# A change to a kernel

A Trainium2 kernel in raw Bass. Each change is traced through the code before it is run; then its result is given, and at the end why.

## The inputs

From the reference program:

~~~python
D_MODEL = 1024
BATCH = 1
SEQ = 512
DEPTH = 1
GRID_W = 64
CTX_LEN = 256
EPS = 1e-6
ROPE_BASE = 10000.0
RET_HEADS = 4
RET_DK = 128
RET_DV = 256
RET_CHUNK = 128
RET_QK_W = RET_HEADS * RET_DK
RET_V_W = RET_HEADS * RET_DV
DIFF_HEADS = 8
DIFF_D = 64
DIFF_QK_W = DIFF_HEADS * 2 * DIFF_D
DIFF_V_W = DIFF_HEADS * 2 * DIFF_D
Q_BLOCK = 128
IN_WIDTHS = (RET_QK_W, RET_QK_W, RET_V_W, RET_V_W, DIFF_QK_W, DIFF_QK_W, DIFF_V_W, D_MODEL, D_MODEL)
IN_COLS = 2 * RET_QK_W + 2 * RET_V_W + 2 * DIFF_QK_W + DIFF_V_W + 2 * D_MODEL
PEER_HEADS = 8
PEER_NKEYS = 128
PEER_EXPERTS = PEER_NKEYS * PEER_NKEYS
PEER_DKEY = 256
PEER_HALF = PEER_DKEY // 2
PEER_TOPK = 16
PEER_TOK_BLOCK = 128
kernel_name = 'hybrid_retention_diffattn_peer_dit_block'
_drawn_inputs = setup_inputs
def setup_inputs(seed: int = 0) -> dict:
    key = jax.random.key(seed)
    ks = jax.random.split(key, 23)
    f32 = jnp.float32
    def nrm(k, shape, s):
        return jax.random.normal(k, shape, f32) * s
    def gain(k, shape):
        return 1.0 + 0.05 * jax.random.normal(k, shape, f32)
    decay_base = -5.0 - jnp.arange(RET_HEADS, dtype=f32)
    return {
        'x': nrm(ks[0], (BATCH, SEQ, D_MODEL), 1.0),
        'c': nrm(ks[1], (BATCH, D_MODEL), 1.0),
        'ctx': nrm(ks[2], (BATCH, CTX_LEN, D_MODEL), 1.0),
        'c_ctx': nrm(ks[3], (D_MODEL,), 1.0),
        'w_mod': nrm(ks[4], (DEPTH, D_MODEL, 6 * D_MODEL), 0.5 * D_MODEL ** -0.5),
        'b_mod': nrm(ks[5], (DEPTH, 6 * D_MODEL), 0.02),
        'pre_mix_g': gain(ks[6], (DEPTH, D_MODEL)),
        'post_mix_g': gain(ks[7], (DEPTH, D_MODEL)),
        'pre_ffn_g': gain(ks[8], (DEPTH, D_MODEL)),
        'post_ffn_g': gain(ks[9], (DEPTH, D_MODEL)),
        'w_in': nrm(ks[10], (DEPTH, D_MODEL, IN_COLS), D_MODEL ** -0.5),
        'ret_decay_fwd': decay_base[None] + nrm(ks[11], (DEPTH, RET_HEADS), 0.1),
        'ret_decay_bwd': decay_base[None] + nrm(ks[12], (DEPTH, RET_HEADS), 0.1),
        'ret_gn_g': gain(ks[13], (DEPTH, RET_V_W)),
        'diff_lambda': nrm(ks[14], (DEPTH, 4, DIFF_D), 0.1),
        'diff_gn_g': gain(ks[15], (DEPTH, DIFF_V_W)),
        'w_br_ret': nrm(ks[16], (DEPTH, RET_V_W, D_MODEL), RET_V_W ** -0.5),
        'w_br_diff': nrm(ks[17], (DEPTH, DIFF_V_W, D_MODEL), DIFF_V_W ** -0.5),
        'w_out': nrm(ks[18], (DEPTH, D_MODEL, D_MODEL), D_MODEL ** -0.5),
        'peer_w_q': nrm(ks[19], (DEPTH, D_MODEL, PEER_HEADS * PEER_DKEY), D_MODEL ** -0.5),
        'peer_sub_keys': nrm(ks[20], (DEPTH, PEER_HEADS, 2, PEER_NKEYS, PEER_HALF), PEER_HALF ** -0.5),
        'peer_u': nrm(ks[21], (DEPTH, PEER_EXPERTS, D_MODEL), D_MODEL ** -0.5),
        'peer_v': nrm(ks[22], (DEPTH, PEER_EXPERTS, D_MODEL), D_MODEL ** -0.5),
    }
def setup_inputs(seed=0):
    import zlib
    import numpy as np
    out = dict(_drawn_inputs(seed))
    spreads = {}
    factors = {'post_ffn_g': 3.795}
    for name, (base, spread) in spreads.items():
        noise = np.random.default_rng([zlib.crc32(name.encode()), seed]).standard_normal(out[name].shape)
        drawn = base * np.exp(spread * noise) if base else spread * noise
        out[name] = jnp.asarray(drawn.astype(out[name].dtype))
    for name, factor in factors.items():
        out[name] = (out[name] * factor).astype(out[name].dtype)
    return out
~~~

## The kernel

This version passes the check below. Parts that the changes do not touch are left out, as marked.

~~~python
import math
from contextlib import ExitStack
import numpy as np
import concourse.bass as bass
from concourse import mybir
F32 = mybir.dt.float32
F32R = mybir.dt.float32r
U32 = mybir.dt.uint32
ACT = mybir.ActivationFunctionType
ALU = mybir.AluOpType
AX = mybir.AxisListType
P = 128
D = 1024
KT = D // P
T = 512
TC = 256
TA = T + TC
NT = T // P
NTA = TA // P
GRID_W = 64
EPS = 1e-6
LAM_INIT = 0.8 - 0.6 * math.exp(0.0)
RH, RDK, RDV = 4, 128, 256
DH, DD = 8, 64
# ... lines 25 to 31 left out
PH, PK, TOPK = 8, 128, 16
PDK = 256
USLOTS = VSLOTS = 8
NDIAG = 4
V_CREDIT = 32
LAG_W = (NT - 1) * P
M1W = 2 * NT * P - P
M2W = T + TC - P
G1 = 256
ROPE_W = 384
NEG = -3.0e38
B_MOD, PRE_MIX, POST_MIX, PRE_FFN, POST_FFN, RET_GN, DIFF_GN, NROWS = 0, 48, 56, 64, 72, 80, 88, 96
RET_BANK = (0, 1, 2, 4, 0, 1)
FILL = ((("p", 0), ("p", 1), ("t", 0)), (("p", 2), ("t", 1)),
        (("t", 2), ("m", 0), ("p", 3), ("p", 4), ("t", 3)), (("t", 4), ("p", 5), ("m", 1)))
def shape_constants():
# ... lines 48 to 51 left out
    small = np.concatenate([np.eye(P, dtype=np.float32), np.tile(np.arange(16, dtype=np.float32), (P, 1))], axis=1)
    tok = np.arange(T)
    pos = np.stack([tok // GRID_W, tok % GRID_W], axis=1).astype(np.float32)
    def table(half):
        inv = np.power(np.float32(10000.0), -(np.arange(half, dtype=np.float32) / np.float32(half))).astype(np.float32)
        ang = (pos[:, :, None] * inv).astype(np.float32)
        cos, sin = np.cos(ang), np.sin(ang)
        both = np.stack([cos, cos], axis=2).reshape(T, 4 * half)
        return [both, (-sin).reshape(T, 2 * half), sin.reshape(T, 2 * half)]
    rope = np.concatenate(table(RDK // 4) + table(DD // 4), axis=1)
    return small.astype(np.float32), dist.astype(np.float32), rope.astype(np.float32)
def build(nc, x, ctx, c_pair, w_mod, rows, w_in, decays, lam, w_br_ret, w_br_diff, w_out,
# ... lines 64 to 66 left out
    def sb(name, width, dt=F32):
        t = es.enter_context(nc.sbuf_tensor(name, [P, width], dt))
        place[name] = nc.sbuf_base - 4 * width
        return t
    def half_of(name, region, first, width):
        return nc.alloc_sbuf_tensor_at(name, [P, width], F32R, offset=place[region] + 4 * first)
    ps = es.enter_context(nc.psum_tensor("ps", [P, 8, 512], F32))
# ... lines 74 to 78 left out
    work = sb("work", 8 * D)
    tables = sb("tables", 2 * M1W + 3 * M2W + M1W)
    rope_t = sb("rope_t", NT * ROPE_W)
    small_t = sb("small_t", P + 16)
    vT = sb("vT", NROWS)
    stat = sb("stat", 672)
    ones = sb("ones", P)
    def ks(ap, k=KT):
        return ap.rearrange("p (k n) -> p k n", k=k)
    UW = KT * TA
    u_raw = ks(wring[:, 0:UW])
    u_lo, u_hi = ks(half_of("u_lo", "wring", 0, UW)[:, :]), ks(half_of("u_hi", "region_u", 0, UW)[:, :])
    GW = KT * G1
    slots = []
    for n, (region, name, first) in enumerate(((wring, "wring", UW), (wring, "wring", UW + 2 * GW), (region_o, "region_o", 0))):
        slots.append((ks(region[:, first:first + GW]), ks(half_of(f"w_lo_{n}", name, first, GW)[:, :]),
                      ks(half_of(f"w_hi_{n}", name, first + GW, GW)[:, :])))
    gate_raw = [ks(region_z[:, b * GW:(b + 1) * GW]) for b in range(2)]
    branch_raw = [ks(region_y[:, b * GW:(b + 1) * GW]) for b in range(2)]
    TW = KT * T
    branch_hi = [ks(half_of("z_hi", "region_u", 0, TW)[:, :]), ks(half_of("on_hi", "wring", 0, TW)[:, :])]
    branch_lo = [ks(half_of("z_lo", "region_z", 0, TW)[:, :]), ks(half_of("on_lo", "region_ab", TW, TW)[:, :])]
    DW, DHALF = KT * 3 * P, KT // 2 * 3 * P
    d_raw = [ks(wring[:, UW:UW + DW]), ks(tables[:, 0:DW])]
    d_lo = [ks(half_of("d_lo_0", "wring", UW, DW)[:, :]), ks(half_of("d_lo_1", "tables", 0, DW)[:, :])]
    d_hi_0 = half_of("d_hi_0", "wring", UW + DW, DW)
    d_hi = [[ks(d_hi_0[:, j * DHALF:(j + 1) * DHALF], KT // 2) for j in range(2)],
            [ks(half_of("d_hi_1a", "tables", DW, DHALF)[:, :], KT // 2),
             ks(half_of("d_hi_1b", "region_z", 0, DHALF)[:, :], KT // 2)]]
    mod_w = ks(region_z[:, DHALF:DHALF + GW])
    mod_row = region_z[0:2, DHALF + GW:DHALF + GW + 512]
    WC = [r[:, 0:KT * 512].rearrange("p (k n) -> p k n", k=KT)
          for r in (wring[:, UW:UW + KT * 512], wring[:, UW + KT * 512:], region_z, region_u)]
    ident, iota16 = small_t[:, 0:P], small_t[:, P:P + 16]
    mT = fT = region_u[:, 0:KT * T].rearrange("p (k t) -> p k t", k=KT)
    y_sb = region_y[:, 0:NT * D].rearrange("p (t n) -> p t n", t=NT)
# ... lines 115 to 121 left out
    gate = work[:, :].rearrange("p (n t c) -> p n t c", n=4, t=NT)
# ... lines 123 to 130 left out
    at = [0]
    def piece(region, n, dt=None):
        a = region[:, at[0]:at[0] + n]
        at[0] += n
        return a if dt is None else a.bitcast(dt)
# ... lines 136 to 153 left out
    mod_row1 = work[0:2, 2048:4096]
# ... lines 155 to 157 left out
    csil = piece(stat, 2 * KT).rearrange("p (k j) -> p k j", j=2)
# ... lines 159 to 205 left out
    modps = ps[:, 5, 416:512].rearrange("p (c j) -> p c j", j=2)
    made = {}
    def s(name):
        if name not in made:
            made[name] = es.enter_context(nc.semaphore(name))
        return made[name]
    stood = {}
    def stand(eng, name):
        eng.sem_inc(s("stood_" + name), 1)
    w_in_v = w_in.rearrange("(k p) n -> p k n", p=P)
    w_mod_v = w_mod.rearrange("(p k) n -> p k n", k=KT)
    br_v = [w.rearrange("(k p) n -> p k n", p=P) for w in (w_br_ret, w_br_diff, w_out)]
    w_q_v = w_q.rearrange("(k p) n -> p k n", p=P)
    x_v = x.rearrange("(t p) n -> p t n", p=P)
    ctx_v = ctx.rearrange("(t p) n -> p t n", p=P)
    out_v = out.rearrange("(t p) n -> p t n", p=P)
    C1 = 512
    block = es.enter_context(nc.Block())
    @block.sync
    def _(sp):
        def load(dst, src, name):
            return sp.dma_start(dst, src).then_inc(s(name), 16)
        load(cin, c_pair.rearrange("(p k) j -> p (k j)", k=KT), "ld_c")
        load(small_t[:, :], small, "ld_small")
        load(rowsT[0:NROWS, :], rows, "ld_rows")
        load(WC[0], w_mod_v[:, :, 0:C1], "w_mod1_0")
        load(x_in[:, 0:NT, :], x_v, "ld_x")
        load(x_in[:, NT:NTA, :], ctx_v, "ld_ctx")
        load(dec, decays.partition_broadcast(P), "ld_dec")
        load(lamb, lam.partition_broadcast(P), "ld_lam")
        for n in range(1, 4):
            load(WC[n], w_mod_v[:, :, n * C1:(n + 1) * C1], f"w_mod1_{n}")
        def ret_load(h, j):
            for dst, base, width in (((0, RQ0, RDK), (RDK, RK0, RDK)), ((0, RV0, RDV),), ((0, RG0, RDV),))[j]:
                load(slots[j][0][:, :, dst:dst + width], w_in_v[:, :, bass.ds(h * width + base, width)], f"ret_w_{j}")
        def diff_load(h, b):
            for j, base in enumerate((DQ0, DK0, DV0)):
                load(d_raw[b][:, :, j * P:(j + 1) * P], w_in_v[:, :, bass.ds(h * P + base, P)], f"diff_w_{b}")
        def mod_load(h, j):
            load(mod_w, w_mod_v[:, :, bass.ds(h * C1 + 4 * C1 + j * G1, G1)], "mod_w")
        sp.wait_ge(s("mod1_used"), 1)
        ret_load(0, 0)
        sp.wait_ge(s("mod1_used"), 2)
        ret_load(0, 1)
        load(rope_t[:, :].rearrange("p (t n) -> p t n", t=NT), rope.rearrange("(t p) n -> p t n", p=P), "ld_rope")
        load(tables[:, 0:2 * M1W + 2 * M2W], dist, "ld_dist")
        ret_load(0, 2)
        with sp.Fori(1, RH) as h:
            sp.wait_ge(s("r_proj"), 10 * h - 4)
            ret_load(h, 0)
# ... lines 256 to 264 left out
        mod_load(0, 1)
        def diff_step(h, b, ahead=True):
            sp.wait_ge(s("mod_used"), 2 * h)
            mod_load(h, 0)
            if ahead:
                sp.wait_ge(s("d_proj"), 6 * h)
                diff_load(h + 1, b)
            sp.wait_ge(s("mod_used"), 2 * h + 1)
            mod_load(h, 1)
# ... lines 274 to 277 left out
        for n in range(8):
# ... lines 279 to 282 left out
            else:
                sp.wait_ge(s("gate_split"), n - 1)
            load(gate_raw[n % 2], w_in_v[:, :, n * G1 + GR0:(n + 1) * G1 + GR0], f"gate_w_{n % 2}")
        for n in range(8):
# ... lines 287 to 297 left out
        with sp.Fori(0, PH - 1) as h:
            sp.wait_ge(s("q_proj"), 2 * h + 2 * NT)
            load(wq_t, w_q_v[:, :, bass.ds(h * PDK + PDK, PDK)], "ld_wq")
            load(keys_t, keys[bass.ds(h + 1, 1)].rearrange("o a k d -> k (o a) d"), "ld_wq")
        for t in range(NT):
            sp.wait_ge(s("y_ready"), t + 1)
            load(out_v[:, t, :], acc[:, t, :], "stored")
        sp.wait_ge(s("stored"), NT * 16)
    @block.tensor
    def _(pe):
        def product(out_ap, lhs, rhs, n=KT):
            for k in range(n):
                last = pe.matmul(out_ap, lhs(k), rhs(k), start=(k == 0), stop=(k == n - 1))
            return last
        def product3(out_ap, t, hi, lo, src=(u_hi, u_lo)):
            tile = slice(t * P, (t + 1) * P)
            for k in range(KT):
                pe.matmul(out_ap, src[0][:, k, tile], hi(k), start=(k == 0), stop=False)
                pe.matmul(out_ap, src[0][:, k, tile], lo(k), start=False, stop=False)
                last = pe.matmul(out_ap, src[1][:, k, tile], hi(k), start=False, stop=(k == KT - 1))
            return last
        def slot_product(out_ap, t, n, src=(u_hi, u_lo)):
            return product3(out_ap, t, lambda k: slots[n][2][:, k, :], lambda k: slots[n][1][:, k, :], src)
        pe.wait_ge(s("csil_ready"), 1)
        def turn_mod1(n):
            pe.wait_ge(s("mod1_row"), n + 1)
            for j in range(4):
                last = pe.transpose(modps[:, n * 4 + j, :], mod_row1[:, (4 * n + j) * P:(4 * n + j + 1) * P], ident[0:2, 0:2])
            last.then_inc(s("mod1_turned"), 1)
        def mod1(n):
            pe.wait_ge(s(f"w_mod1_{n}"), 16)
            product(ps[0:2, 6 + n % 2, :], lambda k: csil[:, k, :], lambda k: WC[n][:, k, :]).then_inc(s("mod1_used"), 1)
        mod1(0)
        pe.wait_ge(s("ld_small"), 16)
        for t in range(NTA):
            pe.wait_ge(s("xn_ready"), t + 1)
            if t >= 2:
                pe.wait_ge(s("xt_act"), t - 1)
                pe.wait_ge(s("xt_dve"), t - 1)
            for k in range(KT):
                last = pe.transpose(ps[:, 2 * (t % 2) + k // 4, (k % 4) * P:(k % 4 + 1) * P],
                                    x_in[:, t, k * P:(k + 1) * P], ident)
            last.then_inc(s("x_turned"), 1)
        for n in range(1, 4):
            mod1(n)
            turn_mod1(n - 1)
        turn_mod1(3)
        pe.wait_ge(s("ld_rows"), 16)
        pe.transpose(ps[:, 4, 0:NROWS], rowsT[0:NROWS, :], small_t[0:NROWS, 0:NROWS]).then_inc(s("rows_turned"), 1)
        with pe.Fori(0, RH // 2) as i:
            for b in range(2):
                h = 2 * i + b
                def turn(t):
                    pe.wait_ge(s("r_took"), 10 * h + t + 3)
                    pe.wait_ge(s("r_tfree"), 6 * h + t + 1)
                    if t == 1:
                        pe.wait_ge(s("r_yfree"), NT * h + 2)
                    if t < NT:
                        pe.transpose(ps[:, 4 - t % 2, 0:P], rot[:, t % 2, 0:P], ident)
                    pe.transpose(ps[:, 4 - t % 2, P:2 * P], rot[:, t % 2, P:2 * P], ident).then_inc(s("r_turned"), 1)
                for u in range(NTA + NT):
                    if u in (0, 2, 4):
# ... lines 360 to 369 left out
                    if u < NTA:
                        slot_product(ps[:, 6 + u % 2, 0:G1], t, 0)
                    slot_product(ps[:, 6 + u % 2, G1:2 * G1], t, 1 if u < NTA else 2).then_inc(s("r_proj"), 1)
                    if 1 <= u <= NTA:
                        turn(u - 1)
# ... lines 375 to 380 left out
                for t in range(NT):
# ... lines 382 to 384 left out
                    product(ps[:, 3 + 2 * (t % 2), 0:RDV], lambda j: aT[:, j, t * P:(t + 1) * P],
                            lambda j: v_sb[:, j, :], NTA).then_inc(s("r_y"), 1)
        def project(h, b, t):
            pe.wait_ge(s("d_tfree"), 6 * h + t + 1)
            if t in (0, 3):
                pe.wait_ge(s("d_row"), 2 * h + 1 + (1 if t else 0))
            lo = 0 if t < NT else P
            product3(ps[:, 6 + t % 2, lo:3 * P], t, lambda k: d_hi[b][k // 4][:, k % 4, lo:3 * P],
                     lambda k: d_lo[b][:, k, lo:3 * P]).then_inc(s("d_proj"), 1)
        def turn_d(h, t):
            pe.wait_ge(s("d_took"), 6 * h + t + 1)
            pe.wait_ge(s("d_vcopied"), 6 * h + t + 1)
            for a in range(0 if t < NT else 1, 2):
                last = pe.transpose(ps[:, 6 + t % 2, a * P:(a + 1) * P], rot[:, t % 2, a * P:(a + 1) * P], ident)
            last.then_inc(s("d_turned"), 1)
        def mod(h, u):
            pe.wait_ge(s("mod_w"), 32 * h + 16 * u + 16)
            pe.wait_ge(s("d_tfree"), 6 * h + 3 * u + 4)
            product(ps[0:2, 7 - u, 0:G1], lambda k: csil[:, k, :], lambda k: mod_w[:, k, :])\
                .then_inc(s("mod_used"), 1)
        def turn_mod(h):
            pe.wait_ge(s("d_row"), 2 * h + 3)
            for j in range(4):
                pe.matmul(modps[:, bass.ds(h * 4 + 16 + j, 1), :].rearrange("p c j -> p (c j)"),
                          mod_row[:, j * P:(j + 1) * P], ident[0:2, 0:2], start=True, stop=True)
        def fill(h, b, step):
            for kind, u in FILL[step]:
                if kind == "p":
                    project(h, b, u)
                elif kind == "t":
                    turn_d(h, u)
                else:
                    mod(h, u)
        def scores(h, b, t):
            for a in range(2):
                pe.wait_ge(s("d_exp"), 2 * (NT * h + t) + a + 1)
                for lo, hi in ((0, 512), (512, TA)):
                    mm = pe.matmul(ps[:, 2 * a + lo // 512, 0:hi - lo], qTd[b][a * DD:(a + 1) * DD, t * P:(t + 1) * P],
                                   kTd[b][a * DD:(a + 1) * DD, lo:hi], start=True, stop=True)
                mm.then_inc(s("d_score"), 1)
        def first_scores(h, b):
            pe.wait_ge(s("d_tfree"), 6 * h + NTA + 2)
            scores(h, b, 0)
        def head(h, b, ahead):
            for t in range(NT):
                if ahead:
                    if t == 0:
                        pe.wait_ge(s("diff_split"), h + 2)
                    fill(h + 1, 1 - b, t)
                pe.wait_ge(s("d_ofree"), NT * h + t + 1)
                if t == 0:
                    turn_mod(h)
                pe.wait_ge(s("d_comb"), NT * h + t + 1)
                for j in range(NTA):
                    mm = pe.transpose(ps[:, 4 + j // 4, (j % 4) * P:(j % 4 + 1) * P],
                                      prob[:, t % 2, 0, j * P:(j + 1) * P], ident)
                mm.then_inc(s("d_aturned"), 1)
                if t + 1 < NT:
                    scores(h, b, t + 1)
                elif ahead:
                    turn_d(h + 1, NTA - 1)
                pe.wait_ge(s("d_acopied"), NT * h + t + 1)
                product(ps[:, 5, 256:384], lambda j: dT[:, j * P:(j + 1) * P],
                        lambda j: v_d[b][:, j, :], NTA).then_inc(s("d_o"), 1)
            if ahead:
                first_scores(h + 1, 1 - b)
        pe.wait_ge(s("r_took"), 10 * RH + 2)
        pe.wait_ge(s("diff_split"), 1)
        for step in range(NT):
            fill(0, 0, step)
        turn_d(0, NTA - 1)
        first_scores(0, 0)
        with pe.Fori(0, DH // 2 - 1) as i:
            head(2 * i, 0, True)
            head(2 * i + 1, 1, True)
        head(DH - 2, 0, True)
        head(DH - 1, 1, False)
        def gate_piece(n, b, between=None):
            pe.wait_ge(s("gate_split"), n + 1)
            for t in range(NT):
                pe.wait_ge(s("g_free"), 4 * n + t + 1)
                slot_product(ps[:, t, 0:G1], t, b).then_inc(s("g_proj"), 1)
                if between is not None:
                    between(2 * t)
                    between(2 * t + 1)
        def row_half(n):
            if n >= 2:
                pe.wait_ge(s("row_copied"), n - 1)
            for k in range(4):
                pe.wait_ge(s("diag8"), 4 * n + k + 1)
                pe.matmul(ps[:, 6 + n % 2, k * P:(k + 1) * P], ones[:, :], row_diag[:, k, :],
                          start=True, stop=True).then_inc(s("row_mm"), 1)
        def turn_branch(n):
            t, src = n % NT, (y_sb if n < NT else o_sb)
            pe.wait_ge(s("branch_normed"), n + 1)
            if n >= 2:
                pe.wait_ge(s("branch_copied"), n - 1)
            elif n == 1:
                pe.wait_ge(s("row_copied"), 8)
            for k in range(KT):
                last = pe.transpose(ps[:, 4 + 2 * (n % 2) + k // 4, (k % 4) * P:(k % 4 + 1) * P],
                                    src[:, t, k * P:(k + 1) * P], ident)
            last.then_inc(s("branch_turned"), 1)
        with pe.Fori(0, 3) as i:
            for b in range(2):
                gate_piece(2 * i + b, b)
        gate_piece(6, 0, row_half)
        gate_piece(7, 1, turn_branch)
        pe.wait_ge(s("branch_copied"), 2 * NT)
        pe.wait_ge(s("g_free"), 32 + 4)
        with pe.Fori(0, 2) as n:
            for c in range(2):
                for b in range(2):
                    pe.wait_ge(s("br_split"), 4 * n + 2 * c + b + 1)
                    for t in range(NT):
                        if c == 0:
                            pe.wait_ge(s("branch_split"), NT * b + t + 1)
                        pe.wait_ge(s("br_free"), 16 * n + 8 * c + 4 * b + t + 1)
                        slot_product(ps[:, 4 * b + t, 0:G1], t, b, (branch_hi[b], branch_lo[b])).then_inc(s("br_proj"), 1)
        for t in range(NT):
            pe.wait_ge(s("m_ready"), 3 * NT + t + 1)
            if t >= 2:
                pe.wait_ge(s("m_copied"), t - 1)
            for k in range(KT):
                last = pe.transpose(ps[:, 2 * (t % 2) + k // 4, (k % 4) * P:(k % 4 + 1) * P],
                                    gate[:, k // 4, t, (k % 4) * P:(k % 4 + 1) * P], ident)
            last.then_inc(s("m_turned"), 1)
        def keys_of(h, bank):
            pe.wait_ge(s("ld_wq"), 32 * h + 32)
            for a in range(2):
                last = pe.transpose(ps[:, bank, a * P:(a + 1) * P], keys_t[:, a, :], ident)
            last.then_inc(s("keys_turned"), 1)
        def queries_of_tile(t):
# ... lines 518 to 524 left out
            for a in range(2):
                product(ps[:, 2 + a, 0:P], lambda k: wq_t[:, k, a * P:(a + 1) * P],
                        lambda k: fT[:, k, t * P:(t + 1) * P]).then_inc(s("q_proj"), 1)
            if t in (1, 2):
                pe.wait_ge(s("topk_done"), t)
# ... lines 530 to 536 left out
        for t in range(NT):
            pe.wait_ge(s("m_copied"), t + 1)
            for n in range(2):
# ... lines 540 to 543 left out
                product(ps[:, 4 + n, :], lambda k: mT[:, k, t * P:(t + 1) * P],
                        lambda k: WC[n][:, k, :]).then_inc(s("mix"), 1)
            if t == 1:
                keys_of(0, 6)
# ... lines 548 to 550 left out
        def query_product(h, a):
            if a == 0:
                keys_of(h, 4)
            else:
                pe.wait_ge(s("q_copied"), 2 * (h + NT - 1) + 1)
            product(ps[:, 5, :], lambda k: wq_t[:, k, a * P:(a + 1) * P], lambda k: fT[:, k, :]).then_inc(s("q_proj"), 1)
        def key_scores(h):
            pe.wait_ge(s("topk_done"), NT * h)
            for a in range(2):
                pe.wait_ge(s("q_copied"), 2 * (h + NT - 1) + a + 1)
                if a == 0:
                    pe.wait_ge(s("keys_copied"), h + 1)
                for t in range(NT):
                    last = pe.matmul(ps[:, 6 + a, t * P:(t + 1) * P], pqT[:, a, t * P:(t + 1) * P], keysT[:, a, :],
                                     start=True, stop=True)
            last.then_inc(s("scored"), 1)
        def weighted_sum(h, t, ahead=False):
            n = NT * h + t
            pe.wait_ge(s("acc_added"), n + 1)
# ... lines 570 to 588 left out
    def _(act):
        def do(out_ap, in_ap, func=ACT.Copy, **kw):
            return act.activation(out_ap, in_ap, func, **kw)
        act.wait_ge(s("ld_c"), 16)
        do(csig, cin, ACT.Sigmoid).then_inc(s("csig"), 1)
        act.wait_ge(s("eps_set"), 1)
        for t in range(NTA):
            if t in (0, NT):
                act.wait_ge(s("ld_x" if t == 0 else "ld_ctx"), 16)
            if t >= 2:
                act.drain()
            do(square_u[:, t % 2, :], x_in[:, t, :], ACT.Square, accum_out=ss[:, t:t + 1])
            if t in (NT - 1, NTA - 1):
                first = 0 if t < NT else NT
                act.drain()
                do(rms[:, first:t + 1], ss[:, first:t + 1], ACT.Sqrt, scale=1.0 / D, bias=eps_t).then_inc(s("x_rms"), 1)
        for t in range(NTA):
            act.wait_ge(s("x_turned"), t + 1)
# ... lines 607 to 609 left out
        do(dec_e, dec, ACT.Exp, scale=math.log(2.0)).then_inc(s("dec_e"), 1)
# ... lines 611 to 614 left out
        act.wait_ge(s("ret_w_1"), 16)
        do(slots[1][2], slots[1][0]).then_inc(s("ret_v_hi"), 1)
        act.wait_ge(s("mod_ready"), 1)
        for g in range(NTA // 2):
# ... lines 619 to 628 left out
        with act.Fori(0, RH // 2) as i:
            for b in range(2):
# ... lines 631 to 636 left out
                def copy_t(t):
                    act.wait_ge(s("r_turned"), 6 * h + t + 1)
                    if t < NT:
                        do(qT[:, t * P:(t + 1) * P], ps[:, 4 - t % 2, 0:P], scale=RDK ** -0.5)
                    last = do(kT[:, t * P:(t + 1) * P], ps[:, 4 - t % 2, P:2 * P])
                    last.then_inc(s("r_tfree"), 1)
                for u in range(NTA + NT):
                    act.wait_ge(s("r_proj"), 10 * h + u + 1)
                    if u < NTA:
                        act.wait_ge(s("r_took"), 10 * h + u + 3)
                        do(v_sb[:, u, :], ps[:, 6 + u % 2, G1:2 * G1]).then_inc(s("r_vcopied"), 1)
                    else:
                        if u >= NTA + 2:
                            act.wait_ge(s("r_took"), 10 * h + u + 1)
                        do(eg[:, u % 2, :], ps[:, 6 + u % 2, G1:2 * G1], ACT.Exp, scale=-1.0).then_inc(s("r_eg"), 1)
                    if 1 <= u <= NTA:
                        copy_t(u - 1)
                for t in range(NT):
                    act.wait_ge(s("r_ystat"), NT * h + t + 1)
                    stand(act, "act")
                    do(y_sb[:, t, bass.ds(h * RDV, RDV)], ps[:, 3 + 2 * (t % 2), 0:RDV]).then_inc(s("r_yfree"), 1)
        act.sem_inc(s("d_tfree"), 2)
        act.sem_inc(s("d_exp"), 2)
        act.sem_inc(s("d_ofree"), 1)
        def copy_v(h, b, u):
            act.wait_ge(s("d_took"), 6 * h + u + 1)
            do(v_d[b][:, u, :], ps[:, 6 + u % 2, 2 * P:3 * P]).then_inc(s("d_vcopied"), 1)
        def copy_qk(h, b, t):
            act.wait_ge(s("d_turned"), 6 * h + t + 1)
            if t < NT:
                do(qTd[b][:, t * P:(t + 1) * P], ps[:, 6 + t % 2, 0:P])
            do(kTd[b][:, t * P:(t + 1) * P], ps[:, 6 + t % 2, P:2 * P]).then_inc(s("d_tfree"), 1)
        def fill(h, b, step):
            for kind, u in FILL[step]:
                if kind == "t":
                    copy_qk(h, b, u)
                elif kind == "p":
                    copy_v(h, b, u)
        def exps(h, t):
            for a in range(2):
                act.wait_ge(s("d_max"), 2 * (NT * h + t) + a + 1)
                table = ps[:, 2 * a:2 * a + 2, :].rearrange("p b n -> p (b n)")[:, 0:TA]
                do(prob[:, t % 2, a, :], table, ACT.Exp, scale=DD ** -0.5,
                   bias=nbias[:, 2 * (t % 2) + a:2 * (t % 2) + a + 1],
                   accum_out=rsum[:, 2 * (t % 2) + a:2 * (t % 2) + a + 1]).then_inc(s("d_exp"), 1)
        def head(h, b, ahead):
            exps(h, 0)
            for t in range(NT):
                if ahead:
                    fill(h + 1, 1 - b, t)
                act.wait_ge(s("d_aturned"), NT * h + t + 1)
                do(dT[:, :], ps[:, 4:6, :].rearrange("p b n -> p (b n)")[:, 0:TA]).then_inc(s("d_acopied"), 1)
                if t + 1 < NT:
                    exps(h, t + 1)
                elif ahead:
                    copy_qk(h + 1, 1 - b, NTA - 1)
                act.wait_ge(s("d_o"), NT * h + t + 1)
                stand(act, "act")
                do(o_sb[:, t, bass.ds(h * P, P)], ps[:, 5, 256:384], scale=rinv[:, 2 * (t % 2):2 * (t % 2) + 1])\
                    .then_inc(s("d_ofree"), 1)
        for step in range(NT):
            fill(0, 0, step)
        copy_qk(0, 0, NTA - 1)
        with act.Fori(0, DH // 2 - 1) as i:
            for b in range(2):
                head(2 * i + b, b, True)
        head(DH - 2, 0, True)
        head(DH - 1, 1, False)
        def gate_hi(n, b):
            act.wait_ge(s(f"gate_w_{b}"), 8 * (n - b) + 16)
            stand(act, "act")
            do(slots[b][2], gate_raw[b]).then_inc(s("gate_hi"), 1)
        act.sem_inc(s("g_free"), 4)
        gate_hi(1, 1)
        act.wait_ge(s("q_sq"), 1)
        do(rmsq[:, 0:16], mv.rearrange("p (n j) -> p n j", j=2)[:, :, 1], ACT.Sqrt, bias=eps_t).then_inc(s("br_rms"), 1)
        do(rmsq[:, 16:48], ssq[:, 16:48], ACT.Sqrt, scale=1.0 / P, bias=eps_t).then_inc(s("br_rms"), 1)
        def sigmoids(n, i, b, between=None):
            for t in range(NT):
                act.wait_ge(s("g_proj"), 4 * n + t + 1)
                stand(act, "act")
                do(gate[:, bass.ds(i, 1), t, b * G1:(b + 1) * G1].rearrange("p o c -> p (o c)"), ps[:, t, 0:G1], ACT.Sigmoid)\
                    .then_inc(s("g_free"), 1)
                if between is not None:
                    between(2 * t)
                    between(2 * t + 1)
        def row_half(n):
            act.wait_ge(s("row_mm"), 4 * n + 4)
            dst = (row_gf, row_ga, row_af, row_bf)[n // 2]
            do(dst[:, (n % 2) * 512:(n % 2 + 1) * 512], ps[:, 6 + n % 2, :]).then_inc(s("row_copied"), 1)
        with act.Fori(0, 3) as i:
            for b in range(2):
                sigmoids(2 * i + b, i, b)
                gate_hi(2 * i + b + 2, b)
        sigmoids(6, 3, 0, row_half)
        def branch_w_hi(n):
            b = n % 2
            act.wait_ge(s(f"br_w_{b}"), 8 * (n - b) + 16)
            if n < 2:
                act.wait_ge(s("g_proj"), 4 * (7 + b))
            else:
                act.wait_ge(s("br_proj"), 4 * (n - 1))
            do(slots[b][2], branch_raw[b]).then_inc(s("br_hi"), 1)
        sigmoids(7, 3, 1, lambda n: branch_w_hi(0) if n == 4 else None)
        for n in range(2 * NT):
            b, tile = n // NT, slice(n % NT * P, (n % NT + 1) * P)
# ... lines 743 to 752 left out
        def copy_tile(t):
            act.wait_ge(s("f_turned"), t + 1)
            do(fT[:, :, t * P:(t + 1) * P], ps[:, 0:2, :].rearrange("p b (k n) -> p (b k) n", n=P)).then_inc(s("f_copied"), 1)
            for a in range(2):
                act.wait_ge(s("q_proj"), 2 * t + a + 1)
                do(pqT[:, a, t * P:(t + 1) * P], ps[:, 2 + a, 0:P]).then_inc(s("q_copied"), 1)
# ... lines 759 to 778 left out
        def copy_queries(h, a):
            if a == 0:
                act.wait_ge(s("keys_turned"), h + 1)
                do(keysT, ps[:, 4, 0:256].rearrange("p (a n) -> p a n", a=2)).then_inc(s("keys_copied"), 1)
            act.wait_ge(s("q_proj"), 2 * (h + NT - 1) + a + 1)
            do(pqT[:, a, :], ps[:, 5, :]).then_inc(s("q_copied"), 1)
        def square_sum(t):
            act.wait_ge(s("acc_added"), NT * PH - 1 + t)
            act.drain()
            do(square_b, acc[:, t, :], ACT.Square, accum_out=ss[:, t:t + 1])
            act.drain()
            do(rms[:, t:t + 1], ss[:, t:t + 1], ACT.Sqrt, scale=1.0 / D, bias=eps_t).then_inc(s("y_rms"), 1)
        def unit(h, t, last=False, ahead=False):
            n, b = NT * h + t, t % 2
            act.wait_ge(s("u_used"), TOPK * n + TOPK + USLOTS)
# ... lines 794 to 798 left out
            for e in range(TOPK):
# ... lines 800 to 804 left out
                act.wait_ge(s("v_used"), TOPK * n + e + 1 - NDIAG + V_CREDIT)
                do(diag[:, e % NDIAG, :], ident, scale=wgt[:, b, e:e + 1]).then_inc(s("diag_ready"), 1)
        with act.Fori(0, PH - 1) as h:
            for t in range(NT):
# ... lines 809 to 816 left out
    def _(dve):
# ... lines 818 to 821 left out
        tt(csil, cin.rearrange("p (k j) -> p k j", j=2), csig.rearrange("p (k j) -> p k j", j=2), ALU.mult)\
            .then_inc(s("csil_ready"), 1)
        dve.wait_ge(s("ld_lam"), 16)
        lam4 = lamb.rearrange("p (a b n) -> p a b n", a=2, b=2)
# ... lines 826 to 828 left out
        for first, end in ((0, NT), (NT, NTA)):
            dve.wait_ge(s("x_rms"), 1 if first == 0 else 2)
            dve.reciprocal(rstd[:, first:end], rms[:, first:end])
            dve.drain()
            for t in range(first, end):
                ts(x_in[:, t, :], x_in[:, t, :], rstd[:, t:t + 1], None, ALU.mult).then_inc(s("xn_ready"), 1)
        for t in range(NTA):
            dve.wait_ge(s("x_turned"), t + 1)
# ... lines 837 to 855 left out
        for n in range(4):
            if n == 3:
                dve.wait_ge(s("ret_v_hi"), 1)
                tt(slots[1][1], slots[1][0], slots[1][2].bitcast(F32), ALU.subtract).then_inc(s("ret_split_1"), 1)
            dve.wait_ge(s("mod1_used"), n + 1)
            cp(mod_row1[:, n * C1:(n + 1) * C1], ps[0:2, 6 + n % 2, :]).then_inc(s("mod1_row"), 1)
        dve.wait_ge(s("rows_turned"), 1)
        cp(vT[:, :], ps[:, 4, 0:NROWS])
        dve.drain()
        dve.wait_ge(s("mod1_turned"), 4)
        tt(modv, modps[:, 0:16, :], vT[:, B_MOD:B_MOD + 16].unsqueeze(2).to_broadcast([P, 16, 2]), ALU.add)
        dve.drain()
# ... lines 868 to 896 left out
        with dve.Fori(0, RH // 2) as i:
            for b in range(2):
# ... lines 899 to 907 left out
                for u in range(NTA + NT):
# ... lines 909 to 913 left out
                    if u < NTA:
                        dve.drain()
                        dve.wait_ge(s("r_proj"), 10 * h + u + 1)
                        if u < NT:
                            rotate(t, bank[:, 0:2 * RDK], 2, RDK // 4, 0).then_inc(s("r_took"), 1)
                        else:
                            cp(rot[:, t % 2, P:2 * P], bank[:, P:2 * P]).then_inc(s("r_took"), 1)
                    else:
                        dve.wait_ge(s("r_eg"), NT * h + t + 1)
# ... lines 923 to 926 left out
                        dve.drain()
                        tt(sg_sb[:, t, bass.ds(h * RDV, RDV)], bank[:, G1:2 * G1], e, ALU.mult).then_inc(s("r_took"), 1)
                dve.drain()
                for j in range(NTA):
# ... lines 931 to 934 left out
                for t in range(NT):
                    dve.wait_ge(s("r_y"), NT * h + t + 1)
                    stand(dve, "dve")
                    dve.bn_stats(bn6[:, bass.ds((h * NT + t) * 6, 6)], ps[:, 3 + 2 * (t % 2), 0:RDV]).then_inc(s("r_ystat"), 1)
        dve.sem_inc(s("d_row"), 1)
        def take(h, t):
            bank = ps[:, 6 + t % 2, :]
            dve.drain()
            dve.wait_ge(s("d_proj"), 6 * h + t + 1)
            if t < NT:
                rotate(t, bank[:, 0:2 * P], 4, DD // 4, 256).then_inc(s("d_took"), 1)
            else:
                cp(rot[:, t % 2, P:2 * P], bank[:, P:2 * P]).then_inc(s("d_took"), 1)
        def fill_d(h, step):
            for kind, u in FILL[step]:
                if kind == "p":
                    take(h, u)
                elif kind == "m":
                    dve.wait_ge(s("mod_used"), 2 * h + u + 1)
                    cp(mod_row[:, u * G1:(u + 1) * G1], ps[0:2, 7 - u, 0:G1]).then_inc(s("d_row"), 1)
        def head_d(h, ahead):
            for t in range(NT):
                for a in range(2):
# ... lines 958 to 961 left out
                    dve.drain()
                    ts(nbias[:, q:q + 1], rmx[:, q:q + 1], -(DD ** -0.5), None, ALU.mult).then_inc(s("d_max"), 1)
                dve.wait_ge(s("d_exp"), 2 * (NT * h + t) + 4)
                q = 2 * (t % 2)
# ... lines 966 to 1014 left out
        for n in range(32):
            if n >= 4:
                dve.wait_ge(s("row_mm"), n - 3)
            k = n % 4
            ts(row_diag[:, k, :], ident, colv[:, n // 8, n % 8:n % 8 + 1], None, ALU.mult).then_inc(s("diag8"), 1)
        dve.sem_inc(s("br_free"), 8)
        dve.wait_ge(s("branch_normed"), 2 * NT)
        dve.wait_ge(s("gate_split"), 8)
        for n in range(2 * NT):
            t, dst, gain = n % NT, (zT if n < NT else onT), (RET_GN if n < NT else DIFF_GN)
# ... lines 1025 to 1028 left out
        for n in range(2 * NT):
            b, tile = n // NT, slice(n % NT * P, (n % NT + 1) * P)
            dve.wait_ge(s("branch_hi"), n + 1)
            tt(branch_lo[b][:, :, tile], (zT, onT)[b][:, :, tile], branch_hi[b][:, :, tile].bitcast(F32), ALU.subtract)\
                .then_inc(s("branch_split"), 1)
        dve.wait_ge(s("g_free"), 32 + 4)
        with dve.Fori(0, 2) as n:
            for c in range(2):
                cols = slice(c * G1, (c + 1) * G1)
                for b in range(2):
                    for t in range(NT):
                        done = 16 * n + 8 * c + 4 * b + t + 1
                        dve.wait_ge(s("br_proj"), done)
                        g = gate[:, bass.ds(n + 2 * b, 1), t, cols].rearrange("p o c -> p (o c)")
                        tt(g, ps[:, 4 * b + t, 0:G1], g, ALU.mult).then_inc(s("br_free"), 1)
                        if b == 1:
                            g0 = gate[:, bass.ds(n, 1), t, cols].rearrange("p o c -> p (o c)")
# ... lines 1046 to 1049 left out
        def residual(t):
# ... lines 1051 to 1061 left out
            tt(f_sb[:, t, :], f_sb[:, t, :], row_bf, ALU.add).then_inc(s("f_ready"), 1)
        def topk(h, t, first=False):
            m = NT * h + t
            dve.drain()
# ... lines 1066 to 1116 left out
        def dot_products(h, t, half):
            n, b = NT * h + t, t % 2
            dve.drain()
            for e in range(half * USLOTS, (half + 1) * USLOTS):
                dve.wait_ge(s(f"u_in_{e % USLOTS}"), 32 * n + 16 * (e // USLOTS) + 16)
                dve.tensor_tensor_reduce(uslot[:, e % USLOTS, :], uslot[:, e % USLOTS, :], f_sb[:, t, :], 1.0, 0.0,
                                         ALU.mult, ALU.add, dots[:, b, e:e + 1]).then_inc(s("u_used"), 1)
        def weights(h, t):
            n, b = NT * h + t, t % 2
            dve.wait_ge(s("gelu_done"), n + 1)
            dve.reciprocal(sinv[:, b:b + 1], ssum[:, b:b + 1])
            dve.drain()
            stt(wgt[:, b, :], gel[:, b, :], sinv[:, b:b + 1], soft[:, b, :], ALU.mult, ALU.mult).then_inc(s("w_ready"), 1)
        def unit(h, t, ahead=True, add=True):
            n = NT * h + t
            for half in range(2):
                dot_products(h, t, half)
            if ahead:
                topk(h + (t + 2) // NT, (t + 2) % NT)
            if add:
                dve.wait_ge(s("v_used"), TOPK * (n - 1) + V_CREDIT)
                accumulate(t + 2)
            weights(h, t)
        def accumulate(t):
            a3 = acc[:, t % NT, :].rearrange("p (b n) -> p b n", b=2)
            return tt(a3, a3, ps[:, 2 * (t % 2):2 * (t % 2) + 2, :], ALU.add).then_inc(s("acc_added"), 1)
# ... lines 1143 to 1147 left out
        topk(0, 0, first=True)
        residual(2)
        topk(0, 1, first=True)
# ... lines 1151 to 1163 left out
        def finish(t):
            dve.wait_ge(s("y_rms"), t + 1)
            dve.reciprocal(rstd[:, t:t + 1], rms[:, t:t + 1])
            dve.drain()
            stt(acc[:, t, :], acc[:, t, :], rstd[:, t:t + 1], row_gf, ALU.mult, ALU.mult)
            dve.drain()
            tt(acc[:, t, :], acc[:, t, :], x1[:, t, :], ALU.add).then_inc(s("y_ready"), 1)
# ... lines 1171 to 1179 left out
    def _(pool):
        def rows_of(table, dst, n, t, half, kind, need):
            for k in range(USLOTS):
                e = half * USLOTS + k
                pool.wait_ge(s(kind + "_used"), TOPK * n + e + 1 + need)
                stand(pool, "pool")
                pool.indirect_dma_start(out=dst[:, k, :], out_offset=None, in_=table,
                                        in_offset=bass.IndirectOffsetOnAxis(ap=idxs[:, t, e:e + 1], axis=0))\
                    .then_inc(s(f"{kind}_in_{k}"), 16)
        def u_rows(n, t, half):
            if half == 0:
                pool.wait_ge(s("idx_ready"), n + 1)
                stand(pool, "pool")
            rows_of(peer_u[:, :], uslot, n, t, half, "u", 0)
        def v_rows(n, t, half):
            rows_of(peer_v[:, :], vslot, n, t, half, "v", V_CREDIT - VSLOTS)
        def split(raw, hi, lo, name):
            stand(pool, "pool")
            for h, r in zip(hi, raw):
                pool.tensor_copy(h, r)
            pool.drain()
            for n, (h, r) in enumerate(zip(hi, raw)):
                last = pool.tensor_tensor(lo[n], r, h.bitcast(F32), ALU.subtract)
            last.then_inc(s(name), 1)
        def in_halves(ap):
            return [ap[:, 0:KT // 2, :], ap[:, KT // 2:KT, :]]
        def ret_split(h, j):
            raw, lo, hi = slots[j]
            pool.wait_ge(s(f"ret_w_{j}"), (32 if j == 0 else 16) * (h + 1))
            split([raw], [hi], [lo], f"ret_split_{j}")
        ret_split(0, 0)
        ret_split(0, 2)
        with pool.Fori(1, RH) as h:
            for j in range(3):
                ret_split(h, j)
        with pool.Fori(0, DH // 2) as i:
            for b in range(2):
                pool.wait_ge(s(f"diff_w_{b}"), 48 * (i + 1))
                split(in_halves(d_raw[b]), d_hi[b], in_halves(d_lo[b]), "diff_split")
        pool.wait_ge(s("gate_w_0"), 16)
        split([gate_raw[0]], [slots[0][2]], [slots[0][1]], "gate_split")
        for n in range(1, 8):
            pool.wait_ge(s("gate_hi"), n)
            pool.tensor_tensor(slots[n % 2][1], gate_raw[n % 2], slots[n % 2][2].bitcast(F32), ALU.subtract)\
                .then_inc(s("gate_split"), 1)
        for n in range(8):
            pool.wait_ge(s("br_hi"), n + 1)
            pool.tensor_tensor(slots[n % 2][1], branch_raw[n % 2], slots[n % 2][2].bitcast(F32), ALU.subtract)\
                .then_inc(s("br_split"), 1)
        u_rows(0, 0, 0)
        v_rows(0, 0, 0)
        u_rows(0, 0, 1)
        u_rows(1, 1, 0)
        v_rows(0, 0, 1)
        u_rows(1, 1, 1)
        with pool.Fori(0, PH - 1) as h:
            for t in range(1, NT + 1):
                for half in range(2):
# ... lines 1238 to 1246 left out
def kernel(**inputs):
# ... lines 1248 to 1263 left out
    for name, value in given.items():
        arrays["in_" + name] = np.ascontiguousarray(value)
        args[name] = nc.dram_tensor("in_" + name, value.shape, mybir.dt.from_np(value.dtype), kind="ExternalInput").ap()
    out = nc.dram_tensor("out_y", (T, D), F32, kind="ExternalOutput").ap()
# ... lines 1268 to 1271 left out
~~~

## The check

Each version is built for the chip and then run in the instruction-level simulator with its race detector on. The run must end, and the outputs must be finite and agree with the reference within bounds. A version can fail by a data race, a semaphore race, a deadlock, NaN or inf, wrong values, a read of memory that it has not written, or a refusal by the build. The simulator fills memory that was never written with NaN and refuses most reads of bytes that still belong to an earlier tile.

## Change 1, to the kernel above

~~~diff
--- before.py
+++ after.py
@@ -93,6 +93,7 @@
     for n, (region, name, first) in enumerate(((wring, "wring", UW), (wring, "wring", UW + 2 * GW), (region_o, "region_o", 0))):
         slots.append((ks(region[:, first:first + GW]), ks(half_of(f"w_lo_{n}", name, first, GW)[:, :]),
                       ks(half_of(f"w_hi_{n}", name, first + GW, GW)[:, :])))
+    gate1_hi = ks(half_of("gate1_hi", "tables", 2 * D, GW)[:, :])
     gate_raw = [ks(region_z[:, b * GW:(b + 1) * GW]) for b in range(2)]
     branch_raw = [ks(region_y[:, b * GW:(b + 1) * GW]) for b in range(2)]
     TW = KT * T
@@ -228,12 +229,11 @@
         load(cin, c_pair.rearrange("(p k) j -> p (k j)", k=KT), "ld_c")
         load(small_t[:, :], small, "ld_small")
         load(rowsT[0:NROWS, :], rows, "ld_rows")
-        load(WC[0], w_mod_v[:, :, 0:C1], "w_mod1_0")
         load(x_in[:, 0:NT, :], x_v, "ld_x")
         load(x_in[:, NT:NTA, :], ctx_v, "ld_ctx")
         load(dec, decays.partition_broadcast(P), "ld_dec")
         load(lamb, lam.partition_broadcast(P), "ld_lam")
-        for n in range(1, 4):
+        for n in range(4):
             load(WC[n], w_mod_v[:, :, n * C1:(n + 1) * C1], f"w_mod1_{n}")
         def ret_load(h, j):
             for dst, base, width in (((0, RQ0, RDK), (RDK, RK0, RDK)), ((0, RV0, RDV),), ((0, RG0, RDV),))[j]:
@@ -318,16 +318,6 @@
             return last
         def slot_product(out_ap, t, n, src=(u_hi, u_lo)):
             return product3(out_ap, t, lambda k: slots[n][2][:, k, :], lambda k: slots[n][1][:, k, :], src)
-        pe.wait_ge(s("csil_ready"), 1)
-        def turn_mod1(n):
-            pe.wait_ge(s("mod1_row"), n + 1)
-            for j in range(4):
-                last = pe.transpose(modps[:, n * 4 + j, :], mod_row1[:, (4 * n + j) * P:(4 * n + j + 1) * P], ident[0:2, 0:2])
-            last.then_inc(s("mod1_turned"), 1)
-        def mod1(n):
-            pe.wait_ge(s(f"w_mod1_{n}"), 16)
-            product(ps[0:2, 6 + n % 2, :], lambda k: csil[:, k, :], lambda k: WC[n][:, k, :]).then_inc(s("mod1_used"), 1)
-        mod1(0)
         pe.wait_ge(s("ld_small"), 16)
         for t in range(NTA):
             pe.wait_ge(s("xn_ready"), t + 1)
@@ -338,9 +328,17 @@
                 last = pe.transpose(ps[:, 2 * (t % 2) + k // 4, (k % 4) * P:(k % 4 + 1) * P],
                                     x_in[:, t, k * P:(k + 1) * P], ident)
             last.then_inc(s("x_turned"), 1)
-        for n in range(1, 4):
-            mod1(n)
-            turn_mod1(n - 1)
+        pe.wait_ge(s("csil_ready"), 1)
+        def turn_mod1(n):
+            pe.wait_ge(s("mod1_row"), n + 1)
+            for j in range(4):
+                last = pe.transpose(modps[:, n * 4 + j, :], mod_row1[:, (4 * n + j) * P:(4 * n + j + 1) * P], ident[0:2, 0:2])
+            last.then_inc(s("mod1_turned"), 1)
+        for n in range(4):
+            pe.wait_ge(s(f"w_mod1_{n}"), 16)
+            product(ps[0:2, 6 + n % 2, :], lambda k: csil[:, k, :], lambda k: WC[n][:, k, :]).then_inc(s("mod1_used"), 1)
+            if n >= 1:
+                turn_mod1(n - 1)
         turn_mod1(3)
         pe.wait_ge(s("ld_rows"), 16)
         pe.transpose(ps[:, 4, 0:NROWS], rowsT[0:NROWS, :], small_t[0:NROWS, 0:NROWS]).then_inc(s("rows_turned"), 1)
@@ -425,6 +423,9 @@
         def first_scores(h, b):
             pe.wait_ge(s("d_tfree"), 6 * h + NTA + 2)
             scores(h, b, 0)
+        def gate_first(t):
+            pe.wait_ge(s("gate_split"), 1)
+            slot_product(ps[:, 6 + t // 2, (t % 2) * G1:(t % 2 + 1) * G1], t, 0).then_inc(s("g_proj"), 1)
         def head(h, b, ahead):
             for t in range(NT):
                 if ahead:
@@ -432,6 +433,8 @@
                         pe.wait_ge(s("diff_split"), h + 2)
                     fill(h + 1, 1 - b, t)
                 pe.wait_ge(s("d_ofree"), NT * h + t + 1)
+                if not ahead and t >= 1:
+                    gate_first(t - 1)
                 if t == 0:
                     turn_mod(h)
                 pe.wait_ge(s("d_comb"), NT * h + t + 1)
@@ -448,6 +451,8 @@
                         lambda j: v_d[b][:, j, :], NTA).then_inc(s("d_o"), 1)
             if ahead:
                 first_scores(h + 1, 1 - b)
+            else:
+                gate_first(NT - 1)
         pe.wait_ge(s("r_took"), 10 * RH + 2)
         pe.wait_ge(s("diff_split"), 1)
         for step in range(NT):
@@ -459,11 +464,16 @@
             head(2 * i + 1, 1, True)
         head(DH - 2, 0, True)
         head(DH - 1, 1, False)
-        def gate_piece(n, b, between=None):
+        def gate_piece(n, b, between=None, hi=None):
             pe.wait_ge(s("gate_split"), n + 1)
             for t in range(NT):
-                pe.wait_ge(s("g_free"), 4 * n + t + 1)
-                slot_product(ps[:, t, 0:G1], t, b).then_inc(s("g_proj"), 1)
+                if hi is None:
+                    pe.wait_ge(s("g_free"), 4 * n + t + 1)
+                    slot_product(ps[:, t, 0:G1], t, b).then_inc(s("g_proj"), 1)
+                else:
+                    pe.wait_ge(s("g_free"), 4)
+                    product3(ps[:, t, 0:G1], t, lambda k: hi[:, k, :], lambda k: slots[b][1][:, k, :])\
+                        .then_inc(s("g_proj"), 1)
                 if between is not None:
                     between(2 * t)
                     between(2 * t + 1)
@@ -485,7 +495,8 @@
                 last = pe.transpose(ps[:, 4 + 2 * (n % 2) + k // 4, (k % 4) * P:(k % 4 + 1) * P],
                                     src[:, t, k * P:(k + 1) * P], ident)
             last.then_inc(s("branch_turned"), 1)
-        with pe.Fori(0, 3) as i:
+        gate_piece(1, 1, hi=gate1_hi)
+        with pe.Fori(1, 3) as i:
             for b in range(2):
                 gate_piece(2 * i + b, b)
         gate_piece(6, 0, row_half)
@@ -707,15 +718,15 @@
             stand(act, "act")
             do(slots[b][2], gate_raw[b]).then_inc(s("gate_hi"), 1)
         act.sem_inc(s("g_free"), 4)
-        gate_hi(1, 1)
         act.wait_ge(s("q_sq"), 1)
         do(rmsq[:, 0:16], mv.rearrange("p (n j) -> p n j", j=2)[:, :, 1], ACT.Sqrt, bias=eps_t).then_inc(s("br_rms"), 1)
         do(rmsq[:, 16:48], ssq[:, 16:48], ACT.Sqrt, scale=1.0 / P, bias=eps_t).then_inc(s("br_rms"), 1)
-        def sigmoids(n, i, b, between=None):
+        def sigmoids(n, i, b, between=None, first=False):
             for t in range(NT):
                 act.wait_ge(s("g_proj"), 4 * n + t + 1)
                 stand(act, "act")
-                do(gate[:, bass.ds(i, 1), t, b * G1:(b + 1) * G1].rearrange("p o c -> p (o c)"), ps[:, t, 0:G1], ACT.Sigmoid)\
+                bank = ps[:, 6 + t // 2, (t % 2) * G1:(t % 2 + 1) * G1] if first else ps[:, t, 0:G1]
+                do(gate[:, bass.ds(i, 1), t, b * G1:(b + 1) * G1].rearrange("p o c -> p (o c)"), bank, ACT.Sigmoid)\
                     .then_inc(s("g_free"), 1)
                 if between is not None:
                     between(2 * t)
@@ -724,7 +735,10 @@
             act.wait_ge(s("row_mm"), 4 * n + 4)
             dst = (row_gf, row_ga, row_af, row_bf)[n // 2]
             do(dst[:, (n % 2) * 512:(n % 2 + 1) * 512], ps[:, 6 + n % 2, :]).then_inc(s("row_copied"), 1)
-        with act.Fori(0, 3) as i:
+        for b in range(2):
+            sigmoids(b, 0, b, first=(b == 0))
+            gate_hi(b + 2, b)
+        with act.Fori(1, 3) as i:
             for b in range(2):
                 sigmoids(2 * i + b, i, b)
                 gate_hi(2 * i + b + 2, b)
@@ -1216,10 +1230,11 @@
             for b in range(2):
                 pool.wait_ge(s(f"diff_w_{b}"), 48 * (i + 1))
                 split(in_halves(d_raw[b]), d_hi[b], in_halves(d_lo[b]), "diff_split")
-        pool.wait_ge(s("gate_w_0"), 16)
-        split([gate_raw[0]], [slots[0][2]], [slots[0][1]], "gate_split")
-        for n in range(1, 8):
-            pool.wait_ge(s("gate_hi"), n)
+        for b, hi in enumerate((slots[0][2], gate1_hi)):
+            pool.wait_ge(s(f"gate_w_{b}"), 16)
+            split([gate_raw[b]], [hi], [slots[b][1]], "gate_split")
+        for n in range(2, 8):
+            pool.wait_ge(s("gate_hi"), n - 1)
             pool.tensor_tensor(slots[n % 2][1], gate_raw[n % 2], slots[n % 2][2].bitcast(F32), ALU.subtract)\
                 .then_inc(s("gate_split"), 1)
         for n in range(8):
~~~

### Trace

1. The diff, in order.
 - `gate1_hi`: a new F32R view of `tables`, floats 2048 to 4096.
 - SP: `WC[0]` is loaded after x, ctx, decays and lam.
 - PE: the first mod product moves behind the x transposes (banks 6 and 7, `modps` in bank 5; `mod1_used`, `mod1_row`).
 - PE: `gate_first(t)` writes banks 6 and 7 inside the last diff head and increments `g_proj`.
 - PE: `gate_piece(1, 1, hi=gate1_hi)` uses banks 0 to 3; the loop then starts at 1.
 - ACT: `gate_hi(1, 1)` is removed, `sigmoids(..., first=True)` reads banks 6 and 7, and the first two pieces are unrolled.
 - Pool: it splits pieces 0 and 1 itself, then waits `gate_hi` at n - 1.

2. Can the moved mod product deadlock or clobber a bank? The order is product 0 (bank 6), product 1 (bank 7), turn 0, product 2 (bank 6), turn 1, product 3 (bank 7), turn 2, turn 3. Product 2 follows turn 0, whose `mod1_row` wait of 1 proves that DVE has copied bank 6. Product 3 follows turn 1, with `mod1_row` at 2. At n == 3 DVE waits for `ret_v_hi`, which needs `ret_w_1`, which needs `mod1_used` at 2; PE reaches 2 without DVE's fourth copy. The x transposes need only x, `ident` and `xn_ready`. The `csil_ready` wait moves but still precedes the first use of `csil`. No cycle.

3. Does `gate1_hi` fit, and is it dead storage? M1W is 896 and M2W is 640, so `tables` holds 2688 + 1920 = 4608 floats; the view ends at 4096. It overlaps `d_lo_1` (0 to 3072) and `d_hi_1a` (3072 to 4608). Head 7 is the last to use those, and PE projects it during head 6. Pool writes the view after `gate_w_0` and `gate_w_1`. Those loads overwrite `region_z`, which holds `d_hi_1b` and `mod_row`, so they must be ordered behind those readers. Their waits for n below 2 are left out. Later rows such as `row_af` may also lie in left-out storage; ACT writes them after `row_mm`, which PE issues after piece 1. The printed lines show no fault.

4. Is `slots[1][1]` free when Pool now writes it earlier? It covers `wring` 10240 to 12288, part of `d_hi_0` (9216 to 12288). The last even head is 6, projected during head 5, and Pool has split head 7 before. The high half, 12288 to 14336, is not written before `gate_hi(3, 1)`, which follows `sigmoids(1)`. This closes on the printed layout.

5. Counts of `gate_hi`, `gate_split` and the loads. ACT issues `gate_hi` for pieces 2 to 7, six increments; Pool's n = 2 waits 1 and n = 7 waits 6. `gate_split` reaches 2 after Pool's two splits, then 8. SP's load n = 2 waits 1 and n = 3 waits 2, each after Pool's reads of that raw buffer. `gate_hi(2, 0)` waits `gate_w_0` at 32, that is loads 0 and 2. It overwrites `slots[0][2]` after `g_proj` 4, when PE has finished piece 0. `gate_hi(3, 1)` waits `gate_w_1` at 32. All agree.

6. Counts of `g_free`. ACT seeds 4; piece 0 makes 8, piece 1 makes 12. Piece 1 waits only 4, since piece 0 no longer uses banks 0 to 3. Piece 2, t = 0 waits 9, which is the first sigmoid of piece 1, reading bank 0. The end value is 36, matching `32 + 4`.

7. Are banks 6 and 7 free at the first `gate_first`? In head 7 it first runs at t = 1. `first_scores(7, 1)` waited `d_tfree` at 50, which is the seed 2 plus 48, so ACT's last `copy_qk` is done. `turn_mod(7)` at t = 0 waited `d_row` at 17, so DVE has copied the mod row from bank 6. Both are free.

8. Which banks do the four pieces take? t = 0 and 1 share bank 6; t = 2 and 3 share bank 7, columns 0:256 and 256:512. Each group stops before the next one starts, so the second `start=True` clears bits but harms no finished sum. By the Trainium skill's PSUM page, that clears bits and leaves data. The values hold.

9. Can ACT read a bank while PE writes its other half? The skill's PSUM page states that a TensorE write and a ScalarE access in the same bank and quadrant collide even at disjoint columns, and that ordering must be by bank and quadrant, not by address.
 - Bank 6: PE issues `gate_first(0)` at t = 1 and `gate_first(1)` at t = 2. ACT reaches `sigmoids(0, ...)` after waiting `d_o` at 32, the product of t = 3. Matmuls complete in program order, so both halves are finished. Ordered.
 - Bank 7: PE issues `gate_first(2)` at t = 3, before that `d_o` product, and `gate_first(3)` after it, through `else: gate_first(NT - 1)`. ACT's sigmoid for t = 2 waits `act.wait_ge(s("g_proj"), 4 * n + t + 1)`, which is 3. That count is reached by `gate_first(2)`. ACT then reads bank 7, columns 0:256, while PE's 24 matmuls of `gate_first(3)` write columns 256:512 of the same bank on all 128 partitions.

10. Does another wait close that pair? Between `d_o` at 32 and that read ACT waits `q_sq`, then `g_proj` 1, 2 and 3. `q_sq` comes from DVE lines that are left out; the diff does not change them, and `gate_first(3)` signals only `g_proj` 4. In the other direction, PE's `gate_first(3)` waits only `gate_split` at 1. So neither access follows the other by any printed semaphore. The Sqrt and Sigmoid work on ACT probably delays the read past the matmuls, but delay is not an order. Elsewhere this kernel orders even disjoint columns of one bank: `turn_d` waits `d_vcopied`, and `copy_v` waits `d_took`.

11. Does piece 1 in banks 0 to 3 meet the same problem? Each t has its own bank, and ACT reads bank t after `g_proj` 4 + t + 1. The score readers of head 7 are done, because PE passed the last `d_comb`. `row_half` reuses banks 6 and 7 only in piece 6, after `g_free` 25. Closed.

12. Could `gate_first(0)` hang on `gate_split` at 1? It needs `gate_w_0`, whose wait is left out; the bytes it replaces are last used while PE is in head 6. No hang can be shown.

13. Weighing: counts, aliases and moved reads close on printed lines. What stays open is bank 7 between the sigmoid of t = 2 and the products of `gate_first(3)`, with no order either way. A detector that goes by ordering should report it; one that needs overlap in simulated time might not. The forecast is a PSUM bank conflict.

Verdict before the run: it fails with a data race (chance of passing: 39 in 100).

### Result

The version failed with a data race.

~~~text
PsumBankConflict: PSUM bank conflict (core 0): Activation READ(ps) and the earlier PE WRITE(ps) both use PSUM bank 7, partitions 0-31, and nothing orders them: the earlier instruction is PE instruction #3793 and engine Activation is only synchronized with PE instructions through #3769.
Prior Instruction I-2942 :  PE Matmult out=[dt.float32@ps_set+3840:[[4096, 128], [1, 256]]] in=[dt.float32r@w_hi_0_52_set+1792:[[2048, 128], [1, 256]], dt.float32r@u_lo_49_set+5760:[[6144, 128], [1, 128]]] start_tensor_calc=False stop_tensor_calc=True tile_size=(128, 128) tile_position=(0, 0)  update:S[g_proj]++1
Current Instruction I-5853 : ACT Activation out=[dt.float32@work_set+1024:[[8192, 128], [1, 256]]] in=[dt.float32@ps_set+3584:[[4096, 128], [1, 256]], 0, 1, 0] func=ActivationFunctionType.Sigmoid  update:S[g_free]++1
~~~

## Trying a fix

Step 9 found it: PE's I-2942 at ps+3840 is `gate_first(3)`, ACT's I-5853 at ps+3584 the sigmoid of t = 2, both bank 7. ACT must wait for both halves of each shared bank, in `sigmoids` when `first`; piece 0 alone shares banks.

~~~diff
--- before.py
+++ after.py
@@ -724,5 +724,5 @@
         def sigmoids(n, i, b, between=None, first=False):
             for t in range(NT):
-                act.wait_ge(s("g_proj"), 4 * n + t + 1)
+                act.wait_ge(s("g_proj"), 4 * n + (t | 1 if first else t) + 1)
                 stand(act, "act")
                 bank = ps[:, 6 + t // 2, (t % 2) * G1:(t % 2 + 1) * G1] if first else ps[:, t, 0:G1]
~~~

The waits of piece 0 become 2, 2, 4 and 4, so ACT reads bank 7 only after `gate_first(3)` has finished. That product waits only for `gate_split` at 1, which needs nothing from these sigmoids, so no cycle arises. Counts of `g_proj` and `g_free` do not change. The remaining risk is an overlap of `gate1_hi` with storage or load waits in left-out lines, which the first fault could have hidden. Chance of passing: 84 in 100.

The patched version passed the check.

The run confirms that ordering ACT's read behind both halves of bank 7 clears the report, and no second fault showed; the patched version was not run on a chip. The patch cures the fault. It gives up the overlap of the t = 2 sigmoid with `gate_first(3)`; the count of 2 in bank 6 adds nothing that `d_o` did not order. Issuing `gate_first(3)` before the last `d_o` product would also order the pair, untried.

## Why change 1 failed

The rule is in the Trainium skill's PSUM page: a TensorE write and a ScalarE read in one bank and quadrant collide even at disjoint columns. Before the change each t of a gate piece had its own bank, `ps[:, t, 0:G1]`, so the wait for a tile's own product covered the whole bank. A chip would raise the error, and mostly read wrong data, whenever the two overlap; whether ACT's two Sqrts always delay the read past the write is not run.

The trace in hindsight. The forecast of the failure was right. Steps 9 and 10 decided it and hold.

Step 2 is false where it says "The x transposes need only x, `ident` and `xn_ready`": for t >= 2 they also wait `xt_act` and `xt_dve` at t - 1, whose increments lie in left-out lines. The conclusion of no cycle stands, since the run got past that point.

Step 4 is false where it says "This closes on the printed layout", and step 13 where it says that aliases "close on printed lines". SP loads head 7 after `d_proj` at `6 * h` with h = 6, which is 36 and covers only heads 0 to 5. So Pool's split of head 7 does not show that PE has finished head 6's reads of `d_hi_0`. Steps 3, 4 and 12 all rest on left-out SP waits for the first two gate loads; step 10 rests on the unseen source of `q_sq`. The result settles that `q_sq` gives no order and that the detector goes by ordering. The patched version's pass covers the doubts of steps 3, 4 and 12 in the simulator.

To carry over. When a change puts several products into one PSUM bank, check that every TensorE write there is ordered before or after every access by another engine to the same bank and 32-partition quadrant, even where their columns are disjoint.
